# A change to a kernel

A Trainium2 kernel in raw Bass. Each change is traced through the code before it is run; then its result is given, and at the end why.

## The inputs

From the reference program:

~~~python
D_MODEL = 1024
BATCH = 1
SEQ = 256
DEPTH = 2
GRID_W = 64
CTX_LEN = 256
D_FF = 2816
CONV_WIDTH = 31
CONV_PAD = (CONV_WIDTH - 1) // 2
N_Q_HEADS = 16
N_KV_HEADS = 4
HEAD_DIM = 64
WINDOW = 128
BLOCK = 128
ROPE_BASE = 10000.0
NORM_EPS = 1e-6
N_MOD = 9
N_CONV_LAYERS = (DEPTH + 1) // 2
N_ATTN_LAYERS = DEPTH // 2
Q_DIM = N_Q_HEADS * HEAD_DIM
KV_DIM = N_KV_HEADS * HEAD_DIM
N_HEADS = D_MODEL // HEAD_DIM
MOBA_HEADS = N_HEADS // 2
DIL_HEADS = N_HEADS - MOBA_HEADS
MOBA_BLOCK = 256
MOBA_TOPK = 3
MOBA_QCHUNK = 16
DIL_PAIRS = ((128, 1), (512, 4), (2048, 16))
DIL_BLOCK = 128
NSA_HEADS = N_HEADS
NSA_GROUPS = 4
NSA_HPG = NSA_HEADS // NSA_GROUPS
NSA_CMP_LEN = 32
NSA_CMP_STRIDE = 16
NSA_CMP_HIDDEN = 2 * HEAD_DIM
NSA_SEL_BLOCK = 64
NSA_SEL_TOPN = 16
NSA_WINDOW = 512
NSA_WIN_BLOCK = 128
NSA_QCHUNK = 32
NSA_FORCE = 1.0e6
REL_BUCKETS = 32
REL_MAX_DIST = 2048
FFN_HIDDEN = -((-8 * D_MODEL) // (3 * 256)) * 256
PLE_DIM = 256
N_EVEN = (DEPTH + 1) // 2
def setup_inputs(seed=0):
    out = dict(first_inputs(seed))
    for name, value in second_inputs(seed + 1).items():
        if name != "x":
            out[name + "_2"] = value
    return out
def setup_inputs(seed=0):
    import zlib
    import numpy as np
    out = dict(_drawn_inputs(seed))
    spreads = {}
    factors = {'conv_pw1_b': 8.0,
     'conv_dw_b': 5.316,
     'conv_ln_b': 7.179,
     'conv_pw2_b': 4.038,
     'attn_sink': 8.0,
     'norm_mix_2': 8.0,
     'norm_ffn_2': 5.176,
     'norm_ple_2': 200.0,
     'qn_moba_2': 8.0,
     'kn_moba_2': 8.0,
     'qn_dil_2': 8.0,
     'kn_dil_2': 8.0,
     'qn_nsa_2': 8.0,
     'kn_cmp_2': 100.314,
     'kn_slc_2': 8.0,
     'kn_win_2': 8.0,
     'cmp_k_pos_2': 8.0,
     'cmp_k_b1_2': 64.0,
     'cmp_k_b2_2': 187.564,
     'cmp_v_pos_2': 24.371,
     'cmp_v_b1_2': 200.0,
     'cmp_v_b2_2': 64.0}
    for name, (base, spread) in spreads.items():
        noise = np.random.default_rng([zlib.crc32(name.encode()), seed]).standard_normal(out[name].shape)
        drawn = base * np.exp(spread * noise) if base else spread * noise
        out[name] = jnp.asarray(drawn.astype(out[name].dtype))
    for name, factor in factors.items():
        out[name] = (out[name] * factor).astype(out[name].dtype)
    return out
~~~

## The kernel

This version passes the check below. Parts that the changes do not touch are left out, as marked.

~~~python
from contextlib import ExitStack
import numpy as np
import concourse.bass as bass
from concourse import mybir
F32 = mybir.dt.float32
F32R = mybir.dt.float32r
ALU = mybir.AluOpType
ACT = mybir.ActivationFunctionType
AX = mybir.AxisListType
P = 128
D = 1024
DT = D // P
S = 256
HID = 2816
HT = HID // P
NH, HD, NKV = 16, 64, 4
SLAB_K, SLAB_N = 8, 256
SLAB = SLAB_K * SLAB_N
FIRST, SECOND = slice(0, SLAB // 2), slice(SLAB // 2, SLAB)
# ... lines 20 to 25 left out
SP_ = S + 2 * PAD
NCMP = (S - 32) // 16 + 1
EPS = 1e-6
ROOT_EPS = float(np.float32(EPS ** 0.5))
# ... lines 30 to 54 left out
def rope_tables():
# ... lines 56 to 61 left out
    scale = HD ** -0.5
# ... lines 63 to 87 left out
VCOL = {}
# ... lines 89 to 95 left out
    def __init__(self, kind, slabs=0, T=S, mod=None, layer=0, ada=0, gate=None, how=None, gain=None, what=None):
        self.kind, self.slabs, self.T, self.mod, self.layer = kind, slabs, T, mod, layer
        self.ada, self.gate, self.how, self.gain, self.what = ada, gate, how, gain, what
        self.late, self.feeds, self.norm, self.both, self.direct = False, None, None, False, False
# ... lines 100 to 106 left out
def place_operands(plan):
    home = 0
    for st in plan:
        if st.kind == "norm":
            home = 0 if st.T == 2 * S and plan[plan.index(st) + 1].kind != "qkv" else 48
        st.home = home
        st.g_home = 80 if st.T == 2 * S else 0
def make_plan():
    st = [Stage("start"), Stage("ada", ada=10)]
    both = 2 * S
    for layer in range(2):
        st += [Stage("mods", mod=0, layer=layer, gate=None if layer else False),
               Stage("norm", T=both, how="mod", mod=0)]
# ... lines 120 to 122 left out
        st += [Stage("mods", mod=1, layer=layer),
               Stage("norm", T=both, how="mod", mod=1)]
        if layer == 1:
            st.insert(-1, Stage("mods", mod=2, layer=1))
        if layer == 0:
            st += [Stage("pw1", 8, T=both), Stage("conv"), Stage("pw2", 4, T=both, mod=1),
                   Stage("mods", mod=2, layer=0, gate=False),
                   Stage("norm", T=both, how="mod", mod=2),
                   Stage("up", 22, T=both, ada=22), Stage("mods", mod=2, layer=0, gate=True),
                   Stage("down", 12, T=both, mod=2)]
        else:
            st += [Stage("qkv", 6), Stage("att", what="window"), Stage("wo", 4, T=S, mod=1),
                   Stage("norm", T=S, how="mod", mod=2)]
            st += ffn_stages(1, S, mod=2)
    st[-1].both = True
    for layer in range(2):
        st += [Stage("norm", T=S, how="gain", gain=VCOL["norm_mix"] + DT * layer)]
# ... lines 140 to 144 left out
        st += [Stage("wo", 4, T=S, mod=None),
               Stage("norm", T=S, how="gain", gain=VCOL["norm_ffn"] + DT * layer)]
        st += ffn_stages(layer, S)
        st.insert(-1, Stage("pleload", layer=layer))
        st += [Stage("pleproj", 1, layer=layer), Stage("norm", T=S, how="gain", gain=VCOL["norm_ple"] + DT * layer),
               Stage("plegate", 4, layer=layer)]
    st += [Stage("end")]
    for i, norm in enumerate(st):
        if norm.kind == "norm" and norm.how == "gain" and st[i + 1].kind in ("up", "plegate"):
            before = [s for s in st[:i] if s.kind in ("down", "wo")][-1]
            norm.late, st[i + 1].late, before.feeds = True, True, norm
            st[i + 1].norm = norm
    for i, norm in enumerate(st):
        if norm.kind == "norm" and st[i - 1].kind == "plegate":
            st[i - 1].next_norm, norm.carried = norm, True
        if norm.kind == "norm" and not norm.late:
# ... lines 161 to 163 left out
            if st[j].kind in ("down", "pw2", "wo"):
                st[j].direct = norm.direct = True
# ... lines 166 to 168 left out
def plan_with_counts():
    at = dict(up=0, rs=0, inv=0, direct=0, add=0, n=0, m=0, u=0, h=0, sq=0, sum=0, std=0, g=0, q=0, att=0, qk=0, gp=0, ple=0)
    plan = make_plan()
    made, before = 0, None
    for st in plan:
        st.made = made
        st.add0, st.up0, st.rs0 = at["add"], at["up"], at["rs"]
        st.n0, st.m0, st.g0, st.q0, st.qk0, st.att0 = at["n"], at["m"], at["g"], at["q"], at["qk"], at["att"]
        st.gp0, st.ple0, st.inv0, st.direct0 = at["gp"], at["ple"], at["inv"], at["direct"]
        st.u0, st.h0, st.sq0, st.sum0, st.std0 = at["u"], at["h"], at["sq"], at["sum"], at["std"]
# ... lines 179 to 187 left out
        elif st.kind == "norm":
# ... lines 189 to 193 left out
            at["rs"] += 0 if st.how == "mod" else 1
# ... lines 195 to 203 left out
        elif st.kind == "plegate":
            at["ple"] += 4
            at["sq"] += 4 if st.next_norm else 0
        elif st.kind in ("qknorm", "nsa"):
            heads = len(NSA_HEADS) if st.kind == "nsa" else st.slabs
            at["qk"] += heads
            at["sum"] += heads
            at["std"] += heads
        if st.kind in ("down", "pw2", "wo", "ada"):
            at["sq"] += 4
            at["add"] += 3 if st.direct else 4
            at["direct"] += 1 if st.direct else 0
# ... lines 216 to 224 stand in the diff
EXTRA = 10
def landed(n):
    return 16 * (n // 2 + 1)
def ada_loaded(a):
    return 16 if a < 2 else 16 * ((a - EXTRA) // 2 + 1)
def room(m):
    return 1 + m // 2
def freed(m):
    return 2 + m // 2
class Steps:
    def __init__(self, eng, sem):
        self.eng, self.sem, self.n, self.dyn = eng, sem, 0, 0
    def done(self, ins):
        ins.then_inc(self.sem, 1)
        self.n += 1
        self.eng.wait_ge(self.sem, self.n + self.dyn)
# ... lines 241 to 249 left out
def across(ap, n, at=1):
# ... lines 251 to 253 left out
def build(nc, slabs_d, x_d, vec_d, const_d, w2_d, tab_d, hot_d, rope_d, mask_d, p_d, out_d, stop_after=None):
# ... lines 255 to 257 left out
        end.kind = "end"
# ... lines 259 to 263 left out
    with ExitStack() as ctx:
        def sb(name, shape, dt=F32, where=ctx):
            return where.enter_context(nc.sbuf_tensor(name, shape, dt))
        def sem(name):
            return ctx.enter_context(nc.semaphore(name))
# ... lines 269 to 278 left out
        rs = sb("rs", [P, 2 * S])
# ... lines 280 to 283 left out
        eps = sb("eps", [P, 1])
# ... lines 285 to 301 left out
        with ExitStack() as cv:
            ubuf = sb("ubuf", [P, DT, 2, SP_], F32, cv)
# ... lines 304 to 336 left out
            mlp = sb("mlp", [P, 2, SLAB], F32, cm)
        kcsq, kcr = arow[:, 0, 0:64], arow[:, 0, 64:128]
        gate_rows = rs[0:48, 0:S]
        blk = sc[:, :, :].rearrange("p a (b c) -> p (a b) c", c=64).rearrange("p (k l) c -> p k l c", k=2)
        pp = x[:, :, S:2 * S]
        ident = const[:, 0:P]
        headones = const[:, P:2 * P]
        ones = const[:, 2 * P:3 * P]
        rot = const[:, 3 * P:4 * P]
        pick = const[:, NCONST - 4:NCONST]
# ... lines 347 to 352 stand in the diff
        B = [Mod] + [ctx.enter_context(nc.psum_tensor(f"bank{i}", [P, 512], F32)) for i in (5, 6, 7)]
        sums = B[1]
        tok_sums = sums[:, 0:4 * WIDE].rearrange("p (a b) -> p a b", b=WIDE)
        slab_landed = [sem("slab_landed0"), sem("slab_landed1")]
        ada_landed = [sem(f"ada_landed{j}") for j in range(EXTRA)]
        ada_in = [sem("ada_in0"), sem("ada_in1")]
        ada_used = sem("ada_used")
        hi_half = sem("hi_half")
        hi_ready = sem("hi_ready")
        lo_half = sem("lo_half")
# ... lines 363 to 385 left out
        sq_ready = sem("sq_ready")
        sq_added = sem("sq_added")
        sum_done = sem("sum_done")
        std_ready = sem("std_ready")
# ... lines 390 to 409 left out
        d_ready = sem("d_ready")
# ... lines 411 to 489 left out
        def scaled_row(engine, st, k):
            c, s = place(st, k)
            cols = slice(S * s, S * s + S)
# ... lines 493 to 564 left out
        def _(pool):
            nc.gpsimd.memset(eps[:, :], EPS).then_inc(eps_ready, 1)
# ... lines 567 to 589 left out
            def norm_share(st):
                x_final(pool, st)
                pool.wait_ge(rs_ready, st.rs0 + 1)
                for k in range(1, st.items, 2):
                    if k >= 4:
                        pool.wait_ge(h_ready, st.h0 + k - 3)
                    nc.gpsimd.tensor_tensor(ub[:, k % 4, :], x[:, k, 0:S], rs[:, 0:S], ALU.mult).then_inc(u_pool, 1)
# ... lines 597 to 635 left out
        def _(act):
# ... lines 637 to 640 left out
            def hi(n, i=0, per=0, halves=(0, 1)):
# ... lines 642 to 644 left out
                for half in halves:
                    cols, used, ready = ((FIRST, half_used, hi_half), (SECOND, slab_used, hi_ready))[half]
                    if n >= 2:
                        act.wait_ge(used, n - 1 + i * per)
                    nc.scalar.activation(whi[:, n % 2, cols], raw_of(n, cols), ACT.Copy).then_inc(ready, 1)
# ... lines 650 to 666 left out
            def squares(st, first, last):
                for c in range(first, last):
                    if c >= 2:
                        act.wait_ge(sum_done, st.sum0 + c - 1)
                    nc.scalar.activation(sq[:, c % 2, 0:st.T], x[:, c, 0:st.T], ACT.Square).then_inc(sq_ready, 1)
            def root(st):
                act.wait_ge(sum_done, st.sum0 + (1 if st.summed else DT))
                if st.late:
                    nc.scalar.activation(rs[:, 0:st.T], sums[:, 0:st.T], ACT.Sqrt, bias=eps[:, 0:1],
                                         scale=1.0 / D).then_inc(std_ready, 1)
                    return
                if st.both:
                    nc.scalar.activation(rs_tok[:, 2:4], tok_sums[:, 2:4, 0], ACT.Sqrt, bias=eps[:, 0:1],
                                         scale=1.0 / (D * ROOT_EPS * ROOT_EPS))
                n = st.T // P
                nc.scalar.activation(rs_tok[:, 0:n], tok_sums[:, 0:n, 0], ACT.Sqrt,
                                     bias=(eps_sq if st.both else eps)[:, 0:1], scale=1.0 / D).then_inc(std_ready, 1)
            def ada(st):
                for p in range(st.ada // 2):
# ... lines 686 to 689 left out
                    if p in (1, 2):
                        act.wait_ge(x_landed, 16)
                        for g in (2 * p - 2, 2 * p - 1):
                            act.wait_ge(sq_added, st.add0 + g + 1)
                            nc.scalar.activation(sq[:, :, :], x[:, 2 * g:2 * g + 2, :], ACT.Square)\
                                .then_inc(sq_ready, 1)
# ... lines 696 to 732 left out
            def residual(st):
                ks = st.slabs // 4
                hhi, hlo = operand(st.feeds or st)
                def last_squares(m):
                    preload(ACT.Sqrt)
                    act.wait_ge(sq_added, st.add0 + 4)
                    for t in range(2):
# ... lines 740 to 743 left out
                        ins = nc.scalar.activation(sq[:, t, 0:st.T], x[:, 6 + t, 0:st.T], ACT.Square,
                                                   scale=ROOT_EPS if st.both else 1.0)
                        if st.both:
                            g = VCOL["final_g"] + 6 + t
                            ins = nc.scalar.activation(sq[:, t, S:2 * S], x[:, 6 + t, 0:S], ACT.Square,
                                                       scale=vec[:, g:g + 1])
                        ins.then_inc(sq_half if t == 0 else sq_ready, 1)
                def half(i):
                    for c in range(2):
                        for kk in range(ks):
# ... lines 754 to 758 left out
                            if kk == ks - 1:
                                m = st.m0 + c
                                act.wait_ge(acc_free[m % 2], freed(m) + i)
                                if st.feeds:
                                    for t in range(2):
                                        g = st.feeds.gain + 2 * c + t
                                        nc.scalar.activation(hhi[:, bass.ds(2 * c + t + 4 * i, 1), 0:S],
                                                             x[:, bass.ds(2 * c + t + 4 * i, 1), 0:S], ACT.Copy,
                                                             scale=vec[:, bass.ds(g + 4 * i, 1)]).then_inc(h_hi, 1)
                                act.wait_ge(sq_added, st.add0 + c + 1 + 2 * i)
                                ins = nc.scalar.activation(sq[:, :, 0:st.T], x[:, bass.ds(2 * c + 4 * i, 2), 0:st.T],
                                                           ACT.Square, scale=ROOT_EPS if st.both else 1.0)
                                for t in range(2) if st.both else ():
                                    g = VCOL["final_g"] + 2 * c + t + 4 * i
                                    ins = nc.scalar.activation(sq[:, t, S:2 * S], x[:, 2 * c + t + 4 * i, 0:S],
                                                               ACT.Square, scale=vec[:, g:g + 1])
                                ins.then_inc(sq_ready, 1)
# ... lines 776 to 779 left out
                if st.feeds:
                    preload(ACT.Sqrt)
            def norm(st):
# ... lines 783 to 787 left out
                if not st.summed:
                    preload(ACT.Sqrt)
                hhi, hlo = operand(st)
                x_final(act, st)
                if st is not opening:
                    if not st.summed:
# ... lines 794 to 797 left out
                if st.shared:
                    act.wait_ge(rs_spread, st.inv0 + 1)
                    wide = 2 * S if st.both else st.T
                    nc.scalar.activation(rs[:, 0:wide], sums[:, 0:wide], ACT.Copy).then_inc(rs_ready, 1)
                for k in range(st.items):
# ... lines 803 to 810 left out
                    if st.how == "mod":
                        ins = nc.scalar.activation(dst, ub[:, k % 4, :], ACT.Identity,
                                                   bias=mB[:, st.mod, c, s:s + 1])
                    elif k % 2:
                        ins = nc.scalar.activation(dst, ub[:, k % 4, :], ACT.Copy, scale=gain_of(st, c))
# ... lines 816 to 822 left out
            def first_tap(j):
                w, b = VCOL["dw_w"] + CONV_W * j, VCOL["dw_b"] + j
                nc.scalar.activation(v[:, j, :].rearrange("p (s t) -> p s t", s=2), ub2[:, 2 * j:2 * j + 2, 0:S],
                                     ACT.Identity, bias=vec[:, b:b + 1], scale=vec[:, w:w + 1]).then_inc(tap0_ready, 1)
# ... lines 827 to 831 left out
            def diagonals(b):
# ... lines 833 to 835 left out
                for t in range(BLOCK * b, min(BLOCK * b + BLOCK, CONV_W)):
                    for e in range(len(PE_TILES)):
                        at = CONV_W * e + t
                        nc.scalar.activation(diag_hi[:, t % (2 * BLOCK), e, :], ident, ACT.Copy,
                                             scale=tap_hi[:, at:at + 1].bitcast(F32))
                        ins = nc.scalar.activation(diag_lo[:, t % (2 * BLOCK), e, :], ident, ACT.Copy,
                                                   scale=tap_lo[:, at:at + 1])
                ins.then_inc(diag_ready, 1)
            def pw1(st):
# ... lines 845 to 847 left out
                for i in range(4):
# ... lines 849 to 857 left out
                    for t in range(2):
                        at = VCOL["pw1_b"] + DT + t + 2 * i
                        ins = nc.scalar.activation(gate_sb[:, t, :], acc[:, st.m0 % 2, t, :], ACT.Sigmoid,
                                                   bias=vec[:, at:at + 1])
# ... lines 862 to 866 left out
            def conv(st):
                hhi, hlo = operand(st)
                x_final(act, st)
                u_high(6)
                u_high(7)
                for b in range(2, BLOCKS):
                    diagonals(b)
                act.wait_ge(block_used, BLOCKS)
                for j in PE_TILES:
                    ins = nc.scalar.activation(v[:, j, :], conv_out(j), ACT.Identity,
# ... lines 877 to 891 stand in the diff
                    if c >= 2:
                        act.wait_ge(h_ready, st.h0 + c - 1)
                    step.done(nc.scalar.activation(sq[:, c % 2, :], v[:, c, :], ACT.Silu,
                                                   bias=vec[:, VCOL["ln_b"] + c:VCOL["ln_b"] + c + 1]))
                    nc.scalar.activation(hhi[:, c, :], sq[:, c % 2, :], ACT.Copy).then_inc(h_hi, 1)
            def qkv(st):
                for c in range(6):
                    n, m = st.n0 + c, st.m0 + c
                    act.wait_ge(slab_used, n + 1)
                    a = acc[:, m % 2]
# ... lines 902 to 913 left out
            def qknorm(st):
                n, m = st.n0, st.m0
                with act.Fori(0, st.slabs // 2) as i:
                    for c in range(2):
                        act.wait_ge(slab_used, n + c + 1 + 2 * i)
                        nc.scalar.activation(QK[:, bass.ds(4 * i + 2 * c, 2), :], acc[:, (m + c) % 2, :, 0:S], ACT.Copy)
                        nc.scalar.activation(sq[:, c, :], acc[:, (m + c) % 2, :, 0:S], ACT.Square)\
                            .then_inc(acc_free[(m + c) % 2], 1)
                        hi(n + c + 2, i, 2)
                    for c in range(2):
                        act.wait_ge(sum_done, st.sum0 + c + 1 + 2 * i)
                        act.wait_ge(qk_done, st.qk0 + c + 1 + 2 * i)
                        nc.scalar.activation(prod[:, c, :], B[1 + c][:, :], ACT.Sqrt, bias=eps[:, 0:1],
                                             scale=1.0 / HD).then_inc(std_ready, 1)
            def nsa(st):
# ... lines 929 to 938 left out
                def heads(p):
# ... lines 940 to 942 left out
                    nc.scalar.activation(sq[:, c, :], acc[:, (m + p) % 2, :, 0:S], ACT.Square)\
                        .then_inc(acc_free[(m + p) % 2], 1)
                def head_root(p):
                    h = NSA_HEADS.index(p)
                    act.wait_ge(sum_done, st.sum0 + h + 1)
                    act.wait_ge(qk_done, st.qk0 + h + 1)
                    nc.scalar.activation(prod[:, h % 2, :], B[1 + h % 2][:, :], ACT.Sqrt, bias=eps[:, 0:1],
                                         scale=1.0 / HD).then_inc(std_ready, 1)
                def hidden(kv):
                    act.wait_ge(hid_done, kv + 1)
                    nc.scalar.activation(hid[:, kv, :, :].rearrange("p a b -> p (a b)"), B[3 * kv][:, 0:64],
                                         ACT.Gelu_apprx_tanh, bias=vec[:, VCOL["cmp_b1"] + kv:VCOL["cmp_b1"] + kv + 1])\
# ... lines 955 to 975 left out
                step.done(nc.scalar.activation(kf, B[0][:, 64:128], ACT.Identity,
                                               bias=vec[:, VCOL["cmp_k_b2"]:VCOL["cmp_k_b2"] + 1]))
                nc.scalar.activation(kcsq[:, :], kf, ACT.Square).then_inc(cmp_act, 1)
# ... lines 979 to 982 left out
                nc.scalar.activation(kcr[:, :], B[0][:, 128:192], ACT.Sqrt, bias=eps[:, 0:1], scale=1.0 / HD)\
# ... lines 984 to 1021 left out
            def att(st):
                A0 = 32 * st.att0
                def exps(u):
# ... lines 1025 to 1027 left out
                    for s in range(2 if st.what == "nsa" else 1):
                        ins = nc.scalar.activation(probs(st, u)[:, keys * s:keys * (s + 1)],
                                                   probs(st, u)[:, keys * s:keys * (s + 1)], ACT.Exp,
                                                   bias=sp[:, 2 + s:3 + s], accum_out=sp[:, 4 + s:5 + s])
# ... lines 1032 to 1093 left out
            def plegate(st):
                def pair_squares(c):
                    act.wait_ge(ple_added, st.ple0 + c + 1)
                    nc.scalar.activation(sq8[:, 2 * c:2 * c + 2, :], x[:, 2 * c:2 * c + 2, 0:S], ACT.Square)\
                        .then_inc(sq_ready, 1)
# ... lines 1099 to 1116 left out
        def _(dve):
            step = Steps(dve, dve_step)
            def lo(n, i=0, per=0, halves=(0, 1)):
                if n >= NS:
                    return
                for half in halves:
                    cols, ready, low = ((FIRST, hi_half, lo_half), (SECOND, hi_ready, lo_ready))[half]
                    dve.wait_ge(ready, n + 1 + i * per)
                    nc.vector.tensor_tensor(wlo[:, n % 2, cols], raw_of(n, cols),
                                            whi[:, n % 2, cols].bitcast(F32), ALU.subtract).then_inc(low, 1)
# ... lines 1127 to 1141 left out
            def inverse(st):
                dve.wait_ge(std_ready, st.std0 + 1)
                if st.late:
                    nc.vector.reciprocal(rs[:, 0:st.T], rs[:, 0:st.T]).then_inc(rs_ready, 1)
                else:
                    n = 4 if st.both else st.T // P
                    nc.vector.reciprocal(rs_tok[:, 0:n], rs_tok[:, 0:n]).then_inc(inv_ready, 1)
            def ada(st):
                for g in range(4):
                    dve.wait_ge(sq_ready, st.sq0 + g + 1)
                    dve.wait_ge(sq_added, st.add0 + g + 1)
                    nc.vector.tensor_tensor(prod[:, :, :], prod[:, :, :], sq[:, :, :], ALU.add).then_inc(sq_added, 1)
# ... lines 1154 to 1177 left out
            def norm(st):
# ... lines 1179 to 1191 left out
                def low(k):
                    c, s = place(st, k)
                    cols = slice(S * s, S * s + S)
# ... lines 1195 to 1220 left out
            def up_late(st):
                n, m = st.n0, st.m0
                a, b = acc[:, m % 2, :, 0:S], acc[:, (m + 1) % 2, :, 0:S]
                scale = across(rs[:, 0:S], 2)
                ghi, glo = gated_operand(st)
                dve.wait_ge(rs_ready, st.rs0)
                with dve.Fori(0, 11) as i:
                    lo(n + 2, i, 2, (0,))
                    dve.wait_ge(slab_used, n + 1 + 2 * i)
                    nc.vector.tensor_tensor(gate_sb[:, :, 0:S], a, scale, ALU.mult).then_inc(acc_free[m % 2], 1)
# ... lines 1231 to 1233 left out
                    nc.vector.tensor_tensor(prod[:, :, S:2 * S], b, scale, ALU.mult).then_inc(acc_free[(m + 1) % 2], 1)
# ... lines 1235 to 1242 left out
                    nc.vector.tensor_tensor(glo[:, tiles, 0:S], prod[:, :, 0:S], ghi[:, tiles, 0:S].bitcast(F32),
                                            ALU.subtract).then_inc(g_lo, 1)
            def up(st):
# ... lines 1246 to 1250 left out
                for first, count, ada in ((0, both, True), (both, 11 - both, False)):
# ... lines 1252 to 1256 left out
                    with dve.Fori(0, count) as i:
# ... lines 1258 to 1262 left out
                        nc.vector.tensor_tensor(prod[:, :, 0:T], gate_sb[:, :, 0:T], acc[:, (m + 1) % 2, :, 0:T],
                                                ALU.mult).then_inc(acc_free[(m + 1) % 2], 1)
# ... lines 1265 to 1267 left out
                        nc.vector.tensor_tensor(glo[:, tiles, 0:T], prod[:, :, 0:T],
                                                ghi[:, tiles, 0:T].bitcast(F32), ALU.subtract).then_inc(g_lo, 1)
            def residual(st):
# ... lines 1271 to 1276 left out
                step.done(nc.vector.memset(prod[:, :, 0:wide], 0.0))
                if st.kind == "pw2":
                    b2 = VCOL["pw2_b"]
                    step.done(nc.vector.tensor_tensor(gb[:, :, :], mG[:, 1], across(vec[:, b2:b2 + DT], 2, 2), ALU.mult))
                    for c in range(DT):
                        for s in range(2):
                            ins = nc.vector.tensor_scalar(x[:, c, S * s:S * s + S], x[:, c, S * s:S * s + S],
                                                          gb[:, c, s:s + 1], None, ALU.add)
                    step.done(ins)
                def half(i):
                    for c in range(2):
                        m = st.m0 + c
                        for kk in range(ks):
                            n = st.n0 + ks * c + kk
                            last = st.direct and (i, c, kk) == (1, 1, ks - 1)
                            if kk == ks - 1:
# ... lines 1293 to 1295 left out
                                if st.mod is None:
                                    tiles = bass.ds(2 * c + 4 * i, 2)
                                    ins = nc.vector.tensor_tensor(x[:, tiles, 0:S], x[:, tiles, 0:S],
                                                                  acc[:, m % 2, :, 0:S], ALU.add)
                                else:
                                    for t in range(2):
                                        for s in range(st.T // S):
                                            at = bass.ds((2 * c + t) * 2 * S + S * s + i * (8 * S), S)
                                            g = bass.ds(16 * st.mod + 2 * (2 * c + t) + s + 8 * i, 1)
                                            ins = nc.vector.scalar_tensor_tensor(
                                                xf[:, at], acc[:, m % 2, t, S * s:S * s + S], mGf[:, g],
                                                xf[:, at], ALU.mult, ALU.add)
# ... lines 1308 to 1312 left out
                                if st.feeds:
                                    for t in range(2):
# ... lines 1315 to 1317 left out
                                        nc.vector.scalar_tensor_tensor(
                                            hlo[:, tile, 0:S], x[:, tile, 0:S], vec[:, bass.ds(g + 4 * i, 1)],
                                            hhi[:, tile, 0:S].bitcast(F32), ALU.mult, ALU.subtract)\
                                            .then_inc(h_ready, 1)
                                dve.wait_ge(sq_ready, st.sq0 + c + 1 + 2 * i)
                                dve.wait_ge(sq_added, st.add0 + c + 1 + 2 * i)
                                nc.vector.tensor_tensor(prod[:, :, 0:wide], prod[:, :, 0:wide], sq[:, :, 0:wide],
                                                        ALU.add).then_inc(sq_added, 1)
# ... lines 1326 to 1328 left out
            def chain(first, last):
                for i in range(first, last):
# ... lines 1331 to 1340 left out
                    nc.vector.scalar_tensor_tensor(tile, ub2[:, 2 * j:2 * j + 2, t:t + S], vec[:, w:w + 1], tile,
                                                   ALU.mult, ALU.add).then_inc(conv_dve, 1)
            def u_low(j):
                e = j - PE_TILES[0]
                dve.wait_ge(u_split, e + 1)
                nc.vector.tensor_tensor(ulo[:, 2 * e:2 * e + 2, :], ub2[:, 2 * j:2 * j + 2, :],
                                        uhi[:, 2 * e:2 * e + 2, :].bitcast(F32), ALU.subtract).then_inc(ulo_ready, 1)
            def pw1(st):
                nc.vector.memset(ub2[:, :, 0:PAD], 0.0)
                step.done(nc.vector.memset(ub2[:, :, PAD + S:SP_], 0.0))
                w = VCOL["dw_w"] + CONV_W * PE_TILES[0]
                dve.wait_ge(tap_split, 1)
                nc.vector.tensor_tensor(tap_lo[:, :], vec[:, w:w + CONV_W * len(PE_TILES)], tap_hi[:, :].bitcast(F32),
                                        ALU.subtract).then_inc(tap_split, 1)
                a, b = st.m0 % 2, (st.m0 + 1) % 2
                for i in range(4):
# ... lines 1357 to 1365 left out
                    for t in range(2):
                        at = VCOL["pw1_b"] + t + 2 * i
                        ins = nc.vector.scalar_tensor_tensor(
                            ub2[:, 2 * t + 4 * i:2 * t + 4 * i + 2, PAD:PAD + S],
                            acc[:, b, t, :].rearrange("p (s t) -> p s t", s=2), vec[:, at:at + 1],
                            gate_sb[:, t, :].rearrange("p (s t) -> p s t", s=2), ALU.add, ALU.mult)
                    ins.then_inc(acc_free[b], 1)
                    lo(st.n0 + 3 + 2 * i)
            def conv(st):
                hhi, hlo = operand(st)
                u_low(6)
# ... lines 1377 to 1387 stand in the diff
                                                   ALU.mult, ALU.mult).then_inc(u_ready, 1)
                scaled(0)
                scaled(1)
                for c in range(DT):
                    dve.wait_ge(h_hi, st.h0 + c + 1)
                    nc.vector.tensor_tensor(hlo[:, c, :], sq[:, c % 2, :], hhi[:, c, :].bitcast(F32), ALU.subtract)\
                        .then_inc(h_ready, 1)
                    if c + 2 < DT:
                        scaled(c + 2)
            def qkv(st):
                let_pool_load()
                for c in range(6):
# ... lines 1400 to 1409 left out
                    nc.vector.tensor_tensor(tmp, B[1 + j % 2][:, :].rearrange("p (a b) -> p a b", a=2),
                                            across(sin, 2), ALU.mult).then_inc(rope_done, 1)
                    step.done(nc.vector.tensor_tensor(t, t, across(cos, 2), ALU.mult))
                    dve.wait_ge(rope_done, j + 1)
                    step.done(nc.vector.tensor_tensor(t, t, tmp, ALU.add))
            def qknorm(st):
# ... lines 1416 to 1418 left out
                with dve.Fori(0, loops) as i:
# ... lines 1420 to 1422 left out
                    for c in range(2):
                        dve.wait_ge(std_ready, st.std0 + c + 1 + 2 * i)
                        step.done(nc.vector.reciprocal(prod[:, c, :], prod[:, c, :]))
                        tiles = QK[:, bass.ds(2 * c + 4 * i, 2), :]
                        nc.vector.scalar_tensor_tensor(
                            tiles, tiles, vec[:, bass.ds(st.gain + c + 2 * i, 1)],
                            prod[:, c, :].rearrange("p (a b) -> p a b", a=2), ALU.mult, ALU.mult)\
# ... lines 1430 to 1433 left out
            def late_head_norm(i):
                st = [s for s in plan if s.kind == "qknorm"][0]
                c, cols = i // 2, slice(S * (i % 2), S * (i % 2) + S)
                dve.wait_ge(std_ready, st.std0 + c + 7)
                step.done(nc.vector.reciprocal(prod[:, c, cols], prod[:, c, cols]))
                g = st.gain + 6 + c
                step.done(nc.vector.scalar_tensor_tensor(QK[:, 12 + i, :], QK[:, 12 + i, :], vec[:, g:g + 1],
                                                         prod[:, c, cols], ALU.mult, ALU.mult))
                if i % 2:
                    nc.vector.memset(junk[:, :], 0.0).then_inc(qk_done, 1)
            def nsa(st):
                n, m = st.n0, st.m0
                let_pool_load()
                def blocks(kv):
# ... lines 1448 to 1454 left out
                    nc.vector.tensor_tensor(dst, src, pos, ALU.add).then_inc(cmp_dve, 1)
                def head_norm(p):
                    h, j = NSA_HEADS.index(p), NSA_ROWS[p]
                    dve.wait_ge(std_ready, st.std0 + h + 1)
                    step.done(nc.vector.reciprocal(prod[:, h % 2, :], prod[:, h % 2, :]))
                    tiles = QK[:, 2 * j:2 * j + 2, :]
                    nc.vector.scalar_tensor_tensor(
                        tiles, tiles, vec[:, st.gain + j:st.gain + j + 1],
                        prod[:, h % 2, :].rearrange("p (a b) -> p a b", a=2), ALU.mult, ALU.mult).then_inc(qk_done, 1)
# ... lines 1464 to 1480 left out
                nc.vector.tensor_tensor(vcmp[:, :, :], B[3][0:16, 0:256].rearrange("p (a b) -> p a b", a=4),
                                        across(w2[0:16, 192:256], 4), ALU.add).then_inc(cmp_dve, 1)
                lo(n + Q3)
                dve.wait_ge(cmp_act, 2)
                step.done(nc.vector.reciprocal(kcr[:, :], kcr[:, :]))
                kf = kcmp[:, :, :].rearrange("p a b -> p (a b)")
                nc.vector.scalar_tensor_tensor(kf, kf, vec[:, VCOL["kn_cmp"]:VCOL["kn_cmp"] + 1], kcr[:, :],
                                               ALU.mult, ALU.mult).then_inc(cmp_dve, 1)
# ... lines 1489 to 1496 left out
                for q, ncol, at in ((0, 7, P + 31), (1, NCMP, 31)):
# ... lines 1498 to 1505 left out
                    nc.vector.tensor_tensor(pc, pc, across(cst[:, 0, :], ncol, 2), ALU.subtract).then_inc(cmp_dve, 1)
                dve.wait_ge(gates_ready, 1)
                for q, ncol in ((0, 7), (1, NCMP)):
# ... lines 1509 to 1515 left out
                    nc.vector.tensor_tensor(pc, pc, across(cst[:, 2, :], ncol, 2), ALU.mult).then_inc(cmp_dve, 1)
            def att(st):
# ... lines 1518 to 1528 left out
                def biased(u):
                    q, b, h = rows_of(u), u % 6, head_of(u)
                    keys = 512 if win else P * (q + 1)
                    for v in (u, u + 1):
                        dve.wait_ge(s_ready, A0 + v + 1)
                        dve.wait_ge(t_ready, A0 + v + 1)
                        bias = mask[:, q, :] if win else bt[:, head_of(v), P * (1 - q):S]
# ... lines 1536 to 1567 left out
                def out_lo(pair):
                    dve.wait_ge(o_hi, A0 // 4 + pair + 1)
                    nc.vector.tensor_tensor(olo[:, pair, :], out_bank(st, pair)[:, 0:S],
                                            ohi[:, pair, :].bitcast(F32), ALU.subtract).then_inc(o_lo, 1)
# ... lines 1572 to 1597 left out
            def pleload(st):
                phi, plo = ple_operand(st)
                dve.wait_ge(p_split, 2 * st.layer + 1)
                nc.vector.tensor_tensor(plo, ptok[:, :, :], phi.bitcast(F32), ALU.subtract).then_inc(p_split, 1)
            def pleproj(st):
                lo(st.n0 + 2)
            def plegate(st):
                dve.wait_ge(rs_ready, st.rs0)
                for c in range(4):
# ... lines 1607 to 1615 left out
                    nc.vector.tensor_tensor(xx, xx, t, ALU.add).then_inc(ple_added, 1)
# ... lines 1617 to 1624 left out
        def _(pe):
# ... lines 1626 to 1675 left out
            def stay_busy(count, bank=B[3]):
                for _ in range(count):
                    nc.tensor.matmul(bank[:, 0:P], ident, ident, start=True, stop=True)
# ... lines 1679 to 1706 left out
            def added_sums(st):
# ... lines 1708 to 1710 left out
                ins.then_inc(sum_done, 1)
# ... lines 1712 to 1719 left out
            def pair_sums(st, c):
                pe.wait_ge(sq_ready, st.sq0 - 3 + c)
# ... lines 1722 to 1724 left out
            def turned_sums(st):
                if st.carried:
                    stay_busy(10)
                    pair_sums(st, 3).then_inc(sum_done, 1)
# ... lines 1729 to 1732 left out
                if st.direct:
                    pe.wait_ge(sq_half, st.direct0)
                    token_sums(st, sq, 0, False, False)
                    pe.wait_ge(sq_ready, st.sq0)
                    ins = token_sums(st, sq, 1, False, True)
                ins.then_inc(sum_done, 1)
# ... lines 1739 to 1760 left out
            def norm(st):
# ... lines 1762 to 1768 left out
                if st.summed:
                    turned_sums(st)
                else:
                    for c in range(DT):
                        pe.wait_ge(sq_ready, st.sq0 + c + 1)
                        token_sums(st, sq, c % 2, c == 0, c == DT - 1).then_inc(sum_done, 1)
                stay_busy(6 if st.carried else 3)
                spread(st)
                follows = plan[plan.index(st) + 1]
                stay_busy(4 if follows.ada else 8 if follows.kind == "up" else 11)
# ... lines 1779 to 1782 left out
            def up_late(st):
# ... lines 1784 to 1786 left out
                tiles_of(n, m, operand(st), S, paced=st, mid=st.norm).then_inc(slab_used, 1)
# ... lines 1788 to 1845 left out
            def conv(st):
                stay_busy(13)
# ... lines 1848 to 1856 left out
                                           (uhi[:, 2 * e:2 * e + 2, t:t + S], ulo[:, 2 * e:2 * e + 2, t:t + S]),
                                           t == 0, t == CONV_W - 1)
                    ins.then_inc(block_used, 1)
                def mean_of(c, first=False, last=False):
                    return nc.tensor.matmul(B[2][:, :], ones, v[:, c, :], start=first, stop=last)
                m = st.m0 + 2
                pe.wait_ge(conv_dve, CHAIN)
                for j in DVE_EARLY + DVE_LATE:
                    mean_of(j, first=(j == 0))
                pe.wait_ge(acc_free[0], 1 + (m + 1) // 2)
                pe.wait_ge(acc_free[1], 1 + m // 2)
# ... lines 1868 to 1878 stand in the diff
                    pe.wait_ge(acc_free[(st.m0 + j) % 2], freed(st.m0 + j))
                    if j >= 2:
                        pe.wait_ge(rope_done, j - 1)
                    nc.tensor.matmul(B[1 + j % 2][:, :], rot, t, start=True, stop=True).then_inc(rot_done, 1)
                for c in range(6):
                    n, m = st.n0 + c, st.m0 + c
                    slab_there(n)
                    set_free(m)
                    if c < 5:
                        ins = tiles_of(n, m, operand(st), S if c < 4 else 2 * S, paced=st if c == 0 else None)
# ... lines 1889 to 1893 left out
            def qknorm(st):
                n, m = st.n0, st.m0
                with pe.Fori(0, st.slabs // 2) as i:
# ... lines 1897 to 1900 left out
                    for c in range(2):
                        pe.wait_ge(acc_free[(m + c) % 2], freed(m + c) + i)
                        nc.tensor.matmul(B[1 + c][:, :], headones, sq[:, c, :], start=True, stop=True)\
                            .then_inc(sum_done, 1)
            def nsa(st):
# ... lines 1906 to 1912 left out
                def head_sums(p):
                    h = NSA_HEADS.index(p)
                    pe.wait_ge(acc_free[(m + p) % 2], freed(m + p))
                    nc.tensor.matmul(B[1 + h % 2][:, :], headones, sq[:, h % 2, :], start=True, stop=True)\
                        .then_inc(sum_done, 1)
                def hidden(kv):
                    pe.wait_ge(mlp_landed[kv], 16)
                    pe.wait_ge(cmp_dve, kv + 1)
                    for k in range(16):
                        ins = nc.tensor.matmul(B[3 * kv][:, 0:64], mlp[:, kv, P * k:P * k + P], blk[:, kv, k, :],
# ... lines 1923 to 1944 left out
                nc.tensor.matmul(B[0][:, 64:128], w2[:, 0:P], hid[:, 0, :, :].rearrange("p a b -> p (a b)"),
                                 start=True, stop=True).then_inc(cmp_pe, 1)
                for g in range(NKV):
                    ins = nc.tensor.matmul(B[3][0:16, HD * g:HD * g + HD], hid[:, 1, 2 * (g % 2) + g // 2, :],
# ... lines 1949 to 1952 left out
                nc.tensor.matmul(B[0][:, 128:192], headones, kcsq[:, :], start=True, stop=True).then_inc(cmp_pe, 1)
# ... lines 1954 to 1964 left out
                for q in range(2):
                    ins = nc.tensor.transpose(B[3][:, 48 * q:48 * q + 48], gate_rows[:, P * q:P * q + P],
# ... lines 1967 to 1969 left out
                for q, ncol in ((0, 7), (1, NCMP)):
                    if q:
                        pe.wait_ge(gates_ready, 1)
                    for hh in range(8):
                        for par in range(2):
                            bank = B[(1, 2, 3, 0)[2 * q + par]]
                            rows = slice(64 * par, 64 * par + 64)
# ... lines 1977 to 1983 left out
            def att(st):
# ... lines 1985 to 2024 left out
                def scores(u):
# ... lines 2026 to 2030 left out
                    if ab and u == 0:
                        pe.wait_ge(std_ready, st.std0)
# ... lines 2033 to 2219 left out
~~~

## The check

Each version is built for the chip and then run in the instruction-level simulator with its race detector on. The run must end, and the outputs must be finite and agree with the reference within bounds. A version can fail by a data race, a semaphore race, a deadlock, NaN or inf, wrong values, a read of memory that it has not written, or a refusal by the build. The simulator fills memory that was never written with NaN and refuses most reads of bytes that still belong to an earlier tile. The race detector takes semaphore waits and drains, with what follows from them, as order. Queue order serves between TensorE's matmuls and transposes, except in the row-tile case below; on another engine it does not order a compute instruction's write after an earlier compute instruction's read, whatever the distance. It also counts as data races, when nothing orders them, two engines on one PSUM bank and 32-partition quadrant, reads included; two matmuls from different row tiles of one tiling mode into one bank and quadrant; and two Pool instructions in which different Q7 cores both read or both write the same 16 partitions, the cores being counted from each operand's start partition. A wait on an engine's compute instruction covers its earlier compute instructions. Most reads of SBUF or PSUM bytes last written under another tensor's name are refused, padding included.

## Change 1, to the kernel above

~~~diff
--- before.py
+++ after.py
@@ -216,9 +216,9 @@
         if st.kind in ("norm", "conv"):
             st.summed = st.kind == "norm" and before in ("down", "pw2", "wo", "ada")
             st.summed |= st.carried
-            at["sq"] += 0 if st.summed else DT
-            at["sum"] += 1 if st.summed else DT
-            at["std"] += 1
+            at["sq"] += 0 if st.summed else DT if st.kind == "norm" else 2 * DT
+            at["sum"] += 1 if st.summed else DT if st.kind == "norm" else 2
+            at["std"] += 1 if st.kind == "norm" else 2
         if st.kind not in ("mods", "pleload", "pleproj"):
             before = st.kind
     return plan, at["n"]
@@ -347,6 +347,7 @@
         valid = const[:, 4 * P:NCONST - 4].rearrange("p (q c) -> p q c", q=2)
         sq = gate_sb
         ub2 = ubuf[:, :, :, :].rearrange("p a s t -> p (a s) t")
+        ln_sq = ubuf[:, :, :, :].rearrange("p a s t -> p (a s t)")[:, 0:DT * 2 * S].rearrange("p (a t) -> p a t", t=2 * S)
         ub = prod[:, :, :].rearrange("p a (b c) -> p (a b) c", c=S)
         acc = ctx.enter_context(nc.psum_tensor("acc", [P, 2, 2, 512], F32))
         Mod = ctx.enter_context(nc.psum_tensor("Mod", [P, 512], F32))
@@ -877,15 +878,20 @@
                                                bias=vec[:, VCOL["dw_b"] + j:VCOL["dw_b"] + j + 1])
                     if j != PE_TILES[0]:
                         ins.then_inc(acc_free[(j - PE_TILES[0]) // 2], 1)
-                for c in range(DT):
-                    act.wait_ge(d_ready, c + 1)
-                    if c >= 2:
-                        act.wait_ge(sum_done, st.sum0 + c - 1)
-                    nc.scalar.activation(sq[:, c % 2, :], v[:, c, :], ACT.Square).then_inc(sq_ready, 1)
                 preload(ACT.Sqrt)
-                act.wait_ge(sum_done, st.sum0 + 8)
-                nc.scalar.activation(rs[:, :], sums[:, :], ACT.Sqrt, bias=eps[:, 0:1], scale=1.0 / D)\
-                    .then_inc(std_ready, 1)
+                def ln_root(s):
+                    cols = slice(S * s, S * s + S)
+                    act.wait_ge(sum_done, st.sum0 + s + 1)
+                    nc.scalar.activation(rs[:, cols], B[1 + 2 * s][:, cols], ACT.Sqrt, bias=eps[:, 0:1], scale=1.0 / D)\
+                        .then_inc(std_ready, 1)
+                for s in range(2):
+                    for c in range(DT):
+                        if (s, c) == (1, 2):
+                            ln_root(0)
+                        cols = slice(S * s, S * s + S)
+                        act.wait_ge(d_ready, DT * s + c + 1)
+                        nc.scalar.activation(ln_sq[:, c, cols], v[:, c, cols], ACT.Square).then_inc(sq_ready, 1)
+                ln_root(1)
                 preload(ACT.Silu)
                 for c in range(DT):
                     act.wait_ge(u_ready, st.u0 + c + 1)
@@ -1377,11 +1383,17 @@
                 u_low(7)
                 chain(69, CHAIN)
                 dve.wait_ge(mean_done, 1)
-                step.done(nc.vector.tensor_scalar(rs[:, :], B[2][:, :], 1.0 / D, None, ALU.mult))
-                for c in range(DT):
-                    nc.vector.tensor_tensor(v[:, c, :], v[:, c, :], rs[:, :], ALU.subtract).then_inc(d_ready, 1)
-                dve.wait_ge(std_ready, st.std0 + 1)
-                step.done(nc.vector.reciprocal(rs[:, :], rs[:, :]))
+                for s in range(2):
+                    cols = slice(S * s, S * s + S)
+                    for c in range(DT):
+                        nc.vector.scalar_tensor_tensor(v[:, c, cols], B[2][:, cols], -1.0 / D, v[:, c, cols],
+                                                       ALU.mult, ALU.add).then_inc(d_ready, 1)
+                for s in range(2):
+                    cols = slice(S * s, S * s + S)
+                    dve.wait_ge(std_ready, st.std0 + s + 1)
+                    ins = nc.vector.reciprocal(rs[:, cols], rs[:, cols])
+                    if s:
+                        step.done(ins)
                 def scaled(c):
                     g = VCOL["ln_g"] + c
                     nc.vector.scalar_tensor_tensor(v[:, c, :], v[:, c, :], vec[:, g:g + 1], rs[:, :],
@@ -1868,11 +1880,14 @@
                 for j in PE_TILES:
                     ins = mean_of(j, last=(j == PE_TILES[-1]))
                 ins.then_inc(mean_done, 1)
-                for c in range(DT):
-                    pe.wait_ge(sq_ready, st.sq0 + c + 1)
-                    nc.tensor.matmul(sums[:, :], ones, sq[:, c % 2, :], start=(c == 0), stop=(c == DT - 1))\
-                        .then_inc(sum_done, 1)
-                stay_busy(32)
+                for s in range(2):
+                    cols = slice(S * s, S * s + S)
+                    for c in range(DT):
+                        pe.wait_ge(sq_ready, st.sq0 + DT * s + c + 1)
+                        ins = nc.tensor.matmul(B[1 + 2 * s][:, cols], ones, ln_sq[:, c, cols],
+                                               start=(c == 0), stop=(c == DT - 1))
+                    ins.then_inc(sum_done, 1)
+                stay_busy(24, B[2])
             def qkv(st):
                 def rotated(j):
                     t = QK[:, 2 * j:2 * j + 2, :] if j < 4 else kraw[:, :, 0:S]
~~~

### Trace

1. Hunks in order.
   - `plan_with_counts`: for conv, `sq` grows 8 to 16, `sum` 8 to 2, `std` 1 to 2.
   - New view `ln_sq` over `ubuf`, 8 x 512 fp32 per partition.
   - ACT `conv`: the squares go to `ln_sq` in two column halves. `ln_root(s)` reads `B[1]` or `B[3]` and writes half of `rs`.
   - DVE `conv`: the mean is subtracted straight from `B[2]`, with 16 increments of `d_ready`. The reciprocal runs in halves.
   - PE `conv`: two groups of 8 matmuls go into `B[1][:, 0:256]` and `B[3][:, 256:512]`. `sum_done` rises by 2, and `stay_busy(24, B[2])` follows.

2. Counts. The conditional parses as 0 if summed, else `DT` for a norm, else `2 * DT`. A conv stage has `st.summed` false unless it is carried, and `carried` is set only on norms. ACT posts `sq_ready` 2 x 8 = 16 times, PE posts `sum_done` twice and ACT posts `std_ready` twice. All three equal the plan. Later stages take their bases from `sq0`, `sum0` and `std0`, so they shift consistently. The old ACT wait for `sum0 + 8` is gone, and the new ones are `sum0 + 1` and `sum0 + 2`.

3. View bounds. `ubuf` is [P, 8, 2, SP_] with SP_ = 256 + 2*PAD, so it holds at least 4096 elements per partition. The slice `0:DT * 2 * S` is 0:4096 and lies inside. Each ACT trip writes `ln_sq[:, c, cols]` under the name `ubuf`, and PE reads the same slices: (s=0,c=0) is elements 0..255, (0,7) is 3584..3839, (1,7) is 3840..4095. PE reads nothing unwritten, and no space is added.

4. Does the first square overwrite `ub2` while something still reads it? The readers are the DVE chain, DVE `u_low`, ACT `first_tap` and ACT `u_high`.
   - The DVE reads precede the first `d_ready` increment on DVE, and a wait on an engine's compute instruction covers its earlier compute instructions. `act.wait_ge(d_ready, DT * s + c + 1)` therefore orders them.
   - ACT queue order alone would not order ACT's own reads before its writes. `u_low` waits `u_split`, so the u_high reads come back through `d_ready`. `first_tap` posts `tap0_ready`. Its consumer is in the omitted chain lines, but the chain accumulates onto that tile, and its last link precedes `mean_done` by way of `conv_dve`.
   - PE reads `uhi` and `ulo`, which are other tensors.
   - No `ub2` read by Pool is printed.

5. DVE first trips. `dve.wait_ge(mean_done, 1)` follows PE's last `mean_of`. PE had waited `conv_dve` and both `acc_free` semaphores, so every tile of `v` is complete and has been read by PE. That covers both the read-after-write on chain tiles and the overwrite of what PE read. The operands are one PSUM tensor, an immediate and one SBUF tensor. This respects the limit, stated in the Trainium skill's PSUM page, of one PSUM tensor input to a Vector instruction. The arithmetic is mean_sum * (-1/D) + v, the same centred value as before.

6. Can ACT, DVE and PE deadlock around `ln_root(0)`? ACT issues squares (0,0) to (0,7) and then (1,0) and (1,1), giving `sq_ready` sq0+10. PE needs only sq0+8 to post the first `sum_done`. DVE posts all 16 `d_ready` with no wait on ACT between them. ACT then takes sum0+1, writes `rs[:, 0:256]` and continues with (1,2) to (1,7). PE reaches sq0+16 and posts sum0+2, and `ln_root(1)` runs. DVE waits std0+1, then std0+2. No cycle exists.

7. Bank by bank during this overlap.
   - `B[2]`: DVE reads it for 16 instructions while PE writes `B[1]` and then `B[3]`.
   - `B[1]`: ACT reads it in `ln_root(0)` after `sum_done` +1. PE's matmuls for s=1 go to `1 + 2 * s` = 3, so that bank is free of writes.
   - `B[3]`: ACT reads it in `ln_root(1)` while PE runs `stay_busy(24, B[2])`, a different bank.
   - Is DVE still reading `B[2]` when `stay_busy` starts? PE has already waited sq0+16. The last square waited `d_ready` 16, which covers every DVE read. The mean is then dead, so overwriting 128 columns loses nothing.

8. Accumulation bits. Group s=0 starts and stops in `B[1]`, and group s=1 in `B[3]`, with no second open group in either bank. A start clears a bank x quadrant as the Trainium skill's PSUM page says, and neither bank holds live data: `stay_busy(13)` had already overwritten part of `B[3]` at the conv head. Earlier non-PE readers of `B[3]` had to be past before that matmul.

9. `rs`. The first writer in conv was DVE and is now ACT. No norm ahead of conv reads or writes `rs`, since all of them have `how="mod"`, so no earlier access to it has to be ordered before ACT's write. After `ln_root`, DVE takes the reciprocal of each half after its own `std_ready`. `step.done(ins)` is on s=1 only, and its completion covers the s=0 reciprocal. `scaled(0)` then reads all 512 columns safely. `Steps` counts its own `n`, so one fewer step changes nothing.

10. `scaled(c)` overwrites `v`, which ACT squared. `std_ready` +2 follows all 16 squares on ACT, so those reads are closed. The Silu outputs to `sq[:, c % 2, :]` for c = 0 and 1 once relied on `sum_done` +8, because PE read `sq`. PE no longer reads `sq` here, and DVE's last `gate_sb` reads in pw1 lie before `d_ready`. From c = 2 the `h_ready` wait still stands.

11. What reuses `ubuf`'s bytes later? PE now reads them later than the chain did. A writer released by `let_pool_load`, in qkv, comes after DVE has passed `std_ready` +2, hence after PE's last `ln_sq` read. Any loader released earlier in conv would stand in omitted lines, and nothing printed shows one. Likewise PE's pw2 opening is omitted. Its operand comes from `h_ready`, which follows ACT's read of `B[3]`.

12. Smaller checks. `preload(ACT.Sqrt)` now comes before the squares. Square belongs to the cheap filler functions, and the build places the loads in any case. The matmul operands `ones` and `ln_sq` are fp32 with 256 columns, inside one bank.

13. Weighing. No printed line gives a fault. The riskiest new access is the square into `ubuf`'s bytes. `act.wait_ge(d_ready, DT * s + c + 1)` closes it for the readers before, and the `sum_done` to `std_ready` path closes it for those after. The remaining doubt is an unseen loader into the same bytes. The forecast is that the check passes.

Verdict before the run: it passes the check (chance of passing: 85 in 100).

### Result

The version passed the check. It also gave the right result on a Trainium2 chip.

## Why change 1 passed

A near version failed with a data race:

~~~text
PsumBankConflict: PSUM bank conflict (core 0): Activation READ(bank5) and the earlier PE WRITE(bank5) both use PSUM bank 5, partitions 0-31, and nothing orders them: the earlier instruction is PE instruction #2642 and engine Activation is only synchronized with PE instructions through #2640.
Prior Instruction I-7562 :  PE Matmult wait:S[sq_ready]>=18 out=[dt.float32@bank5_set+256:[[512, 128], [1, 256]]] in=[dt.float32@ubuf_set+768:[[4576, 128], [1, 256]], dt.float32@const_set+256:[[546, 128], [1, 128]]] start_tensor_calc=False stop_tensor_calc=False tile_size=(128, 128) tile_position=(0, 0) 
[cut]
~~~

From that version to this one:

~~~diff
--- before.py
+++ after.py
@@ -883,5 +883,5 @@
                     cols = slice(S * s, S * s + S)
                     act.wait_ge(sum_done, st.sum0 + s + 1)
-                    nc.scalar.activation(rs[:, cols], sums[:, cols], ACT.Sqrt, bias=eps[:, 0:1], scale=1.0 / D)\
+                    nc.scalar.activation(rs[:, cols], B[1 + 2 * s][:, cols], ACT.Sqrt, bias=eps[:, 0:1], scale=1.0 / D)\
                         .then_inc(std_ready, 1)
                 for s in range(2):
@@ -1885,7 +1885,8 @@
                     for c in range(DT):
                         pe.wait_ge(sq_ready, st.sq0 + DT * s + c + 1)
-                        ins = nc.tensor.matmul(sums[:, cols], ones, ln_sq[:, c, cols], start=(c == 0), stop=(c == DT - 1))
+                        ins = nc.tensor.matmul(B[1 + 2 * s][:, cols], ones, ln_sq[:, c, cols],
+                                               start=(c == 0), stop=(c == DT - 1))
                     ins.then_inc(sum_done, 1)
-                stay_busy(24)
+                stay_busy(24, B[2])
             def qkv(st):
                 def rotated(j):
~~~

The place most easily broken is the overlap of `ln_root(0)` on ACT with the second half's matmuls on PE. ACT issues squares (1,0) and (1,1) before `ln_root(0)`, so PE may already be running those two matmuls while ACT reads the first sums.

In the near version both used `sums`, which is `B[1]`, bank 5. The message names the pair's PE side: `wait:S[sq_ready]>=18`, output at bank5+256, input at ubuf+768. That is s=1, c=1, since 512 + 256 = 768. PE #2642 is two past #2640, which fits the matmul carrying the first `sum_done` that ACT waited for.

Disjoint columns do not help. By the PSUM skill page, two engines may not use one bank and quadrant at once.

Here `B[1 + 2 * s][:, cols]` puts s=1 in `B[3]`, so ACT reads bank 5 while PE writes bank 7.

Because `ln_root(1)` now reads `B[3]`, the default `stay_busy` bank would collide with it (not run). `stay_busy(24, B[2])` avoids that. DVE's mean reads of `B[2]` are over by then: PE has waited for sq0+16, whose last square waited for `d_ready` 16.

The trace in hindsight. The forecast was right. Step 7 decided it, separating banks 1, 2 and 3 by engine, including the idle matmuls and DVE's reads of `B[2]`. Step 6 correctly placed `ln_root(0)` after squares (1,0) and (1,1). Step 12 is loose: `ones` is `const[:, 2 * P:3 * P]`, 128 columns, as the message's `[1, 128]` shows, and only the `ln_sq` slice and the output have 256; its point that the output stays in one bank holds. Step 13 ranks the squares into `ubuf` as riskiest; the near run shows that the accesses of step 7, while both halves still shared one bank, were the ones that failed. Steps 4 and 11 rested partly on left-out lines: the consumer of `tap0_ready`, possible loaders into those bytes, and the opening of pw2. The pass settles these for the checker, and the chip run gave the right result.

To carry over. When a reduction is split so that one engine reads the first half's sum while PE accumulates the second, check that the halves lie in different PSUM banks, not just different columns, and that filler matmuls avoid any bank still being read.
